# A change to a kernel

A Trainium2 kernel in Tile. Each change is traced through the code before it is run; then its result is given, and at the end why.

## The inputs

From the reference program:

~~~python
D_MODEL = 1024
BATCH = 1
SEQ = 1024
DEPTH = 1
GRID_W = 64
CTX_LEN = 256
EPS = 1e-6
N_MOD = 6
D_RNN = 1024
RG_BLOCKS = 8
RG_BLOCK = D_RNN // RG_BLOCKS
CONV_W = 4
CONV_PAD_L = 2
RG_C = 8.0
MLA_HEADS = 8
QK_NOPE = 64
QK_ROPE = 32
V_HEAD = 64
Q_LORA = 256
KV_LORA = 128
ROPE_BASE = 10000.0
ATTN_SCALE = (QK_NOPE + QK_ROPE) ** -0.5
Q_BLOCK = 128
N_BRANCH = 2
N_EXPERTS = 16
CAPACITY_FACTOR = 2
D_EXPERT = 1024
SPLIT_POINTS = (D_RNN, 2 * D_RNN, 2 * D_RNN + Q_LORA, 2 * D_RNN + Q_LORA + KV_LORA, 2 * D_RNN + Q_LORA + KV_LORA + QK_ROPE)
D_IN = 2 * D_RNN + Q_LORA + KV_LORA + QK_ROPE + N_BRANCH * D_MODEL
kernel_name = "hybrid_rglru_mla_ecmoe_diffusion_layer"
~~~

The reference program's inputs, by name, type and shape:

~~~text
x: float32 [1, 1024, 1024]
c: float32 [1, 1024]
ctx: float32 [1, 256, 1024]
c_ctx: float32 [1024]
w_ada: float32 [1, 1024, 6144]
b_ada: float32 [1, 6144]
g_norm1: float32 [1, 1024]
g_norm2: float32 [1, 1024]
w_in: float32 [1, 1024, 4512]
conv_w: float32 [1, 4, 1024]
conv_b: float32 [1, 1024]
rg_wa: float32 [1, 2, 8, 128, 128]
rg_ba: float32 [1, 2, 1024]
rg_wx: float32 [1, 2, 8, 128, 128]
rg_bx: float32 [1, 2, 1024]
rg_lambda: float32 [1, 2, 1024]
w_rnn_out: float32 [1, 1024, 1024]
g_q_lora: float32 [1, 256]
w_uq: float32 [1, 256, 768]
g_kv_lora: float32 [1, 128]
w_uk: float32 [1, 128, 512]
w_uv: float32 [1, 128, 512]
g_q_nope: float32 [1, 64]
g_q_rope: float32 [1, 32]
g_k_nope: float32 [1, 64]
g_k_rope: float32 [1, 32]
w_mla_out: float32 [1, 512, 1024]
w_o: float32 [1, 1024, 1024]
w_router: float32 [1, 1024, 16]
w_e_gate: float32 [1, 16, 1024, 1024]
w_e_up: float32 [1, 16, 1024, 1024]
w_e_down: float32 [1, 16, 1024, 1024]
~~~

## The kernel

This version passes the check below. Parts that the changes do not touch are left out, as marked.

~~~python
from contextlib import ExitStack
import concourse.bass as bass
import concourse.tile as tile
from concourse import mybir
from concourse._compat import with_exitstack
import concourse._compat as _compat
def _warn_once_fixed(msg, *args, **kwargs):
    kwargs.pop("level", None)
    pass
_compat.warn_once_per_call_stack = _warn_once_fixed
_compat.log.warn_once_per_call_stack = _warn_once_fixed
try:
    import concourse.bass as _b
    _b.log.warn_once_per_call_stack = _warn_once_fixed
except Exception:
    pass
F32 = mybir.dt.float32
F32R = mybir.dt.float32r
I32 = mybir.dt.int32
U32 = mybir.dt.uint32
AF = mybir.ActivationFunctionType
OP = mybir.AluOpType
AX = mybir.AxisListType
P = 128
D = 1024
KD = D // P
SEQ = 1024
NT = SEQ // P
CTX = 256
NCT = CTX // P
TOK = CTX + SEQ
NKT = TOK // P
EPS = 1e-6
HEADS = 8
NOPE = 64
ROPE = 32
HR = ROPE // 2
QD = NOPE + ROPE
KA = QD + 1
VH = 64
QL = 256
KVL = 128
Z2 = QL + KVL + ROPE
SCALE = QD ** -0.5
NE = 16
CAP = 128
C_QKV = 2 * D
C_ZG = 2 * D + Z2
NEG = -3.0e38
PADL = 8
PADR = 120
FIRST = [("w", 0), ("w", 1), ("w", 2), ("w", 3), ("x", 0), ("w", 4), ("x", 1), ("w", 5), ("w", 6), ("w", 7), ("x", 2), ("x", 3)]
@with_exitstack
def layer_kernel(ctx: ExitStack, tc: tile.TileContext, I, rope_tab, out, dbg=None):
    nc = tc.nc
    PSUM = bass.MemoryType.PSUM
    DRAM = bass.MemoryType.DRAM
    def pool(name, **kw):
        return tc.tile_pool(name=name, bufs=1, reuse_waits="tile", **kw)
    x, w_in, w_ada = I["x"][0], I["w_in"][0], I["w_ada"][0]
    consts = ctx.enter_context(tc.tile_pool(name="consts", bufs=1))
    ctx.enter_context(tc.tile_pool(name="padl", bufs=1)).tile([P, PADL], F32, name="padl")
    ctx.enter_context(tc.tile_pool(name="padr", bufs=1, side="right")).tile([P, PADR], F32, name="padr")
    wst = ctx.enter_context(tc.tile_pool(name="wst", bufs=1))
    dram = ctx.enter_context(tc.tile_pool(name="scratch", bufs=1, space=DRAM))
    ps = {}
    def open_psum(name):
        if ps:
            ps["g"].__exit__(None, None, None)
        ps["g"] = pool(name, space=PSUM)
        ps["p"] = ps["g"].__enter__()
    open_psum("ps1")
    def pa(name="pa"):
        return ps["p"].tile([P, 1024], F32, name=name, tag="a", bufs=3)
    def pb(name="pb"):
        return ps["p"].tile([P, 512], F32, name=name, tag="b", bufs=2)
    def split(h, l, src):
        nc.scalar.copy(h, src)
        nc.vector.tensor_tensor(l, src, h.bitcast(F32), OP.subtract)
    def mm3(o, lh, ll, rh, rl, start, stop):
        nc.tensor.matmul(o, lh, rh, start=start, stop=False)
        nc.tensor.matmul(o, lh, rl, start=False, stop=False)
        nc.tensor.matmul(o, ll, rh, start=False, stop=stop)
    def wsplit(src, shape, rt="wr", ht="wh", lt="wl", rb=4, hb=3, lb=3, pl=None, rpl=None):
        pl = pl or wst
        raw = (rpl or pl).tile([P] + shape, F32, name=rt, tag=rt, bufs=rb)
        nc.sync.dma_start(raw, src)
        h = pl.tile([P] + shape, F32R, name=ht, tag=ht, bufs=hb)
        l = pl.tile([P] + shape, F32R, name=lt, tag=lt, bufs=lb)
        split(h, l, raw)
        return h, l
    def krows(w, c0, n):
        return w[:, c0:c0 + n].rearrange("(k p) n -> p k n", p=P)
    def bcast(ap, n):
        return bass.AP(tensor=ap.tensor, offset=ap.offset, ap=[[0, P], [1, n]])
    q_d = dram.tile([HEADS, P, NT, KA], F32, name="q_d")
    k_d = dram.tile([HEADS, P, NKT, KA], F32, name="k_d")
    v_d = dram.tile([HEADS, P, NKT, VH], F32, name="v_d")
    ge_d = dram.tile([KD, P, SEQ], F32, name="ge_d")
    s0_d = dram.tile([KD, P, SEQ], F32, name="s0_d")
    s1_d = dram.tile([KD, P, SEQ], F32, name="s1_d")
    rn_d = dram.tile([KD, P, SEQ], F32, name="rn_d")
    h2_d = dram.tile([SEQ, D], F32, name="h2_d")
    mod_d = dram.tile([4, D], F32, name="mod_d")
    p1c = pool("p1")
    p1 = p1c.__enter__()
    jp = p1.tile([P, P], I32, name="jp")
    nc.gpsimd.iota(jp, pattern=[[1, P]], base=0, channel_multiplier=-1)
    ident = consts.tile([P, P], F32, name="ident")
    nc.vector.tensor_scalar(ident, jp, 0.0, None, op0=OP.is_equal)
    ones = consts.tile([P, 1], F32, name="ones")
    nc.vector.memset(ones, 1.0)
    eps = consts.tile([P, 2], F32, name="eps")
    nc.vector.memset(eps[:, 0:1], EPS)
    nc.vector.memset(eps[:, 1:2], -0.5)
    def rsqrt(ap, shape):
        h = eps[:, 1:2].to_broadcast(shape) if len(shape) == 2 else eps[:, 1:2, None].to_broadcast(shape)
        nc.gpsimd.tensor_tensor(ap, ap, h, OP.pow)
    invn = consts.tile([P, 22], F32, name="invn")
# ... lines 120 to 122 left out
    invq = consts.tile([P, 2, HEADS], F32, name="invq")
    nc.vector.memset(invq[:, 0], 1.0 / (NOPE * SCALE * SCALE))
    nc.vector.memset(invq[:, 1], 1.0 / (ROPE * SCALE * SCALE))
    crow = p1.tile([16, P], F32, name="crow")
    nc.sync.dma_start(crow[0:8, :], I["c"].rearrange("o (k p) -> (o k) p", p=P))
    nc.sync.dma_start(crow[8:16, :], I["c_ctx"].rearrange("(k p) -> k p", p=P))
    warm = pb("warm")
    for _ in range(14):
        nc.tensor.matmul(warm[:, 0:P], ident, ident, start=True, stop=True)
    cp = pb("cp")
    nc.tensor.transpose(cp[:, 0:16], crow, ident[0:16, 0:16])
    sc = consts.tile([P, KD, 2], F32, name="sc")
    nc.scalar.activation(sc.rearrange("p k w -> p w k"), cp[:, 0:16].rearrange("p (w k) -> p w k", w=2), AF.Silu)
    xnp = tc.tile_pool(name="xnp", bufs=1, side="right")
    xn_pool = xnp.__enter__()
    xh = xn_pool.tile([P, KD, TOK], F32R, name="xh")
    xl = xn_pool.tile([P, KD, TOK], F32R, name="xl")
    groups = [(1, [(x, i) for i in range(0, 4)], CTX), (1, [(x, i) for i in range(4, 8)], CTX + 512),
              (0, [(I["ctx"][0], i) for i in range(NCT)], 0)]
    XT, SS = {}, {}
    def load_x(g, js=None):
        if g not in XT:
            SS[g] = p1.tile([P, 8], F32, name="ss", bufs=3)
            XT[g] = []
        for j in js or range(len(groups[g][1])):
            src, i = groups[g][1][j]
            xt = p1.tile([P, D], F32, name="xt", bufs=10)
            nc.sync.dma_start(xt, src[i * P:(i + 1) * P, :])
            XT[g].append(xt)
    def stat_x(g, js=None):
        ss = SS[g]
        js = js or list(range(len(XT[g])))
        for j in js:
            junk = p1.tile([P, D], F32, name="junk", bufs=2)
            if g == 0 or j % 2 == 0:
                nc.scalar.activation(junk, XT[g][j], AF.Square, scale=D ** -0.5, accum_out=ss[:, j:j + 1])
            else:
                nc.vector.scalar_tensor_tensor(junk, XT[g][j], 1.0 / D, XT[g][j], op0=OP.mult, op1=OP.mult,
                                               accum_out=ss[:, j:j + 1])
# ... lines 162 to 164 left out
        for j in js:
            nc.vector.tensor_scalar(XT[g][j], XT[g][j], ss[:, j:j + 1], None, op0=OP.mult)
    modp = [pa("modp") for _ in range(2)]
    macs = p1.tile([P, 2, 512], F32, name="macs")
    def mod_in(k):
        wa = []
        for m in range(2):
            wa.append(p1.tile([P, D], F32, name="wa", tag="wa", bufs=NWA))
# ... lines 173 to 176 left out
        for w in range(2):
            if k == 0:
                nc.vector.tensor_scalar(macs[:, w], wa[1][:, 512:], sc[:, k, w:w + 1], None, op0=OP.mult)
            else:
                nc.vector.scalar_tensor_tensor(macs[:, w], wa[1][:, 512:], sc[:, k, w:w + 1], macs[:, w],
                                               op0=OP.mult, op1=OP.add)
    NWA = 6
    for kind, k in FIRST:
        if kind == "w":
            mod_in(k)
        else:
            load_x(0, [k])
            stat_x(0, [k])
    rows = p1.tile([120, P], F32, name="rows")
    r0 = 0
    RO = {}
    for nm, ap, n in (("g1", I["g_norm1"].rearrange("o (k p) -> (o k) p", p=P), 8),
# ... lines 194 to 202 left out
        r0 += n
    colp = pb("colp")
    nc.tensor.transpose(colp[:, :120], rows, ident[0:120, 0:120])
    colv = consts.tile([P, 120], F32, name="colv")
    nc.vector.tensor_copy(colv, colp[:, :120])
    def col(nm, j, n=1):
        return colv[:, RO[nm] + j:RO[nm] + j + n]
    mo = consts.tile([P, 16, 2], F32, name="mo")
    mrow = [p1.tile([2, D], F32, name="mrow", tag="wa", bufs=NWA) for _ in range(2)]
    for n in range(2):
        nc.scalar.copy(mrow[0][:, n * 512:(n + 1) * 512], modp[0][0:2, n * 512:(n + 1) * 512])
    nc.vector.tensor_copy(mrow[1][:, 0:512], modp[1][0:2, 0:512])
    modc = pb("modc")
    modv = modc[:, 0:32].rearrange("p (d w) -> p d w", w=2)
    for m in range(2):
        for k in range(KD):
            if m == 0 or k < 4:
                nc.tensor.transpose(modv[:, m * KD + k, :], mrow[m][:, k * P:(k + 1) * P], ident[0:2, 0:2])
            else:
                for w in range(2):
                    nc.tensor.matmul(modv[:, m * KD + k, w:w + 1], macs[:, w, (k - 4) * P:(k - 3) * P], ones, start=True, stop=True)
    nc.vector.tensor_tensor(mo, modv, col("bada", 0, 16)[:, :, None].to_broadcast([P, 16, 2]), OP.add)
    A1 = consts.tile([P, KD, 2], F32, name="A1")
# ... lines 226 to 229 left out
    def norm_x(g, ks=range(KD)):
        lat, tiles, off = groups[g]
        w, n = (0 if lat else 1), len(tiles)
        for k in ks:
            pt = pb("pt")
            for j in range(n):
                nc.tensor.transpose(pt[:, j * P:(j + 1) * P], XT[g][j][:, k * P:(k + 1) * P], ident)
            t = p1.tile([P, 512], F32, name="t", bufs=3)
            nc.scalar.activation(t[:, :n * P], pt[:, :n * P], AF.Identity, scale=A1[:, k, w:w + 1], bias=B1[:, k, w:w + 1])
            h = xh[:, k, off:off + n * P]
            nc.vector.tensor_copy(h, t[:, :n * P])
            nc.vector.tensor_tensor(xl[:, k, off:off + n * P], t[:, :n * P], h.bitcast(F32), OP.subtract)
    LT = slice(CTX, TOK)
    items = [(krows(w_in, D + b * P, P), [KD, P]) for b in range(KD)]
    def gate_item(b):
        return ("g", b), [2, 2, P]
    sig_jobs = [(w, b) for b in range(KD) for w in range(2)]
    sig_plan = [1, 1, 1, 2, 1, 1, 2, 3]
    n_early = len(sig_jobs) - sum(sig_plan)
    def sig_item(w, b):
        return krows(w_in, C_ZG + w * D + b * P, P), [KD, P]
    items += [sig_item(*j) for j in sig_jobs[:n_early]]
    items.append((krows(w_in, 0, P), [KD, P]))
# ... lines 253 to 261 left out
    ahead = []
    taken = [0]
    def fetch():
        n = taken[0]
        while len(ahead) < min(n + 1, len(items)):
            src, shape = items[len(ahead)]
            raw = wst.tile([P] + shape, F32, name="wr", tag="wr", bufs=4)
            if isinstance(src, tuple):
                nc.sync.dma_start(raw[:, 0], I["rg_wa"][0, :, src[1]].rearrange("d i j -> i d j"))
                nc.sync.dma_start(raw[:, 1], I["rg_wx"][0, :, src[1]].rearrange("d i j -> i d j"))
            else:
                nc.sync.dma_start(raw, src)
            h = wst.tile([P] + shape, F32R, name="wh", tag="wh", bufs=3)
            l = wst.tile([P] + shape, F32R, name="wl", tag="wl", bufs=3)
            if len(ahead) < NFIRST:
                nc.scalar.copy(h, raw)
                nc.gpsimd.tensor_tensor(l, raw, h.bitcast(F32), OP.subtract)
            else:
                split(h, l, raw)
            ahead.append((h, l))
    def nextw(shape):
        n = taken[0]
        assert items[n][1] == shape, (items[n], shape)
        taken[0] = n + LOOK
        fetch()
        taken[0] = n + 1
        return ahead[n]
    LOOK = 2
    NFIRST = 3
    MP2, N2 = 1, 0
    def zhalf(dst, h, l, n, ks=range(KD)):
        sl = slice(CTX + n * 512, CTX + (n + 1) * 512)
        for k in ks:
            mm3(dst[:, n * 512:(n + 1) * 512], h[:, k, :], l[:, k, :], xh[:, k, sl], xl[:, k, sl], k == 0, k == KD - 1)
    def zblock(dst, ctx_dst=None):
        h, l = nextw([KD, P])
        for n in range(2):
            zhalf(dst, h, l, n)
        if ctx_dst is not None:
            for k in range(KD):
                mm3(ctx_dst, h[:, k, :], l[:, k, :], xh[:, k, 0:CTX], xl[:, k, 0:CTX], k == 0, k == KD - 1)
    taken[0] = NFIRST - 1
    fetch()
    taken[0] = 0
    load_x(1)
    load_x(2)
    first = []
    LOOK = 1
    for j in range(NFIRST):
        h, l = nextw([KD, P])
        first.append((pa("z1"), h, l))
    for k in range(KD):
        norm_x(0, [k])
        for j in range(2):
            zhalf(*first[j], 0, [k])
    stat_x(1)
    zhalf(*first[2], 0)
    norm_x(1)
    stat_x(2)
    norm_x(2)
    LOOK = 2
    p1c.__exit__(None, None, None)
    steps = list(range(4 * KD))
    cur_pool = []
    def mpool():
        return cur_pool[-1]
    macc = {}
    def mod_step(j):
        m, k = divmod(j, KD)
        if k == 0:
            macc[m] = mpool().tile([P, D], F32, name="acc", bufs=1)
            nc.gpsimd.memset(macc[m], 0.0)
            nc.sync.dma_start(macc[m][0:1, :], I["b_ada"][:, (2 + m) * D:(3 + m) * D])
        acc = macc[m]
        raw = wst.tile([P, D], F32, name="wr", tag="wr", bufs=4)
        nc.sync.dma_start(raw, w_ada[k * P:(k + 1) * P, (2 + m) * D:(3 + m) * D])
        nc.vector.scalar_tensor_tensor(acc, raw, sc[:, k, 0:1], acc, op0=OP.mult, op1=OP.add)
        if k == KD - 1:
            row = mpool().tile([1, D], F32, name="g", tag="sg", bufs=1)
            mp = pa("mp")
            for n in range(2):
                sl = slice(n * 512, (n + 1) * 512)
                nc.tensor.matmul(mp[0:1, sl], ones, acc[:, sl], start=True, stop=True)
            nc.scalar.copy(row, mp[0:1, :])
            nc.sync.dma_start(mod_d[m:m + 1, :], row)
    with pool("p2") as p2:
        wqh = p2.tile([P, KD, Z2], F32R, name="wqh")
        wql = p2.tile([P, KD, Z2], F32R, name="wql")
        for j in range(4):
            raw = wst.tile([P, 2, Z2], F32, name="wr", tag="wr", bufs=4)
            nc.sync.dma_start(raw, w_in[2 * j * P:(2 * j + 2) * P, C_QKV:C_QKV + Z2].rearrange("(k p) n -> p k n", p=P))
            split(wqh[:, 2 * j:2 * j + 2], wql[:, 2 * j:2 * j + 2], raw)
        uq = [p2.tile([P, 2, HEADS * QD], F32R, name=f"uq{j}") for j in range(2)]
        for j in range(2):
            raw = wst.tile([P, HEADS * QD], F32, name="wr", tag="wr", bufs=4)
            nc.sync.dma_start(raw, I["w_uq"][0, j * P:(j + 1) * P, :])
            split(uq[0][:, j], uq[1][:, j], raw)
        ukv = [p2.tile([P, 2, 512], F32R, name=f"ukv{j}") for j in range(2)]
        raw = wst.tile([P, 2, 512], F32, name="wr", tag="wr", bufs=4)
# ... lines 361 to 363 left out
        gl = p2.tile([P, Z2], F32, name="gl")
# ... lines 365 to 367 left out
        p2.tile([P, 136], F32, name="pad2")
        gq = p2.tile([P, QD], F32, name="gq")
        nc.sync.dma_start(gq[:, 0:NOPE], bcast(I["g_q_nope"], NOPE))
        nc.sync.dma_start(gq[:, NOPE:QD], bcast(I["g_q_rope"], ROPE))
        gk = p2.tile([P, NOPE], F32, name="gk")
        nc.sync.dma_start(gk, bcast(I["g_k_nope"], NOPE))
        rt = p2.tile([P, NT, 2, HR], F32, name="rt")
        nc.sync.dma_start(rt, rope_tab.rearrange("(t p) w r -> p t w r", p=P))
        def rope(dst1, dst2, x1, x2, cs, sn, shape):
            tmp = p2.tile([P, 2, HEADS, HR], F32, name="rtmp", bufs=1)
            a, b = (tmp[:, j] if len(shape) == 3 else tmp[:, j, 0] for j in range(2))
            nc.vector.tensor_tensor(a, x1, sn, OP.mult)
            nc.vector.tensor_tensor(b, x2, sn, OP.mult)
            nc.vector.tensor_tensor(dst1, x1, cs, OP.mult)
            nc.vector.tensor_tensor(dst1, dst1, b, OP.subtract)
            nc.vector.tensor_tensor(dst2, x2, cs, OP.mult)
            nc.vector.tensor_tensor(dst2, dst2, a, OP.add)
        def zq(i):
            lat = i >= NCT
            c0 = 0 if lat else QL
            zp = pb("zq")
            for k in range(KD):
                mm3(zp[:, c0:Z2], xh[:, k, i * P:(i + 1) * P], xl[:, k, i * P:(i + 1) * P],
                    wqh[:, k, c0:], wql[:, k, c0:], k == 0, k == KD - 1)
            st = p2.tile([P, 40], F32, name="st", bufs=3)
            sq = p2.tile([P, HEADS * QD], F32, name="sq", bufs=1)
            segs = [(0, 0, QL), (1, QL, KVL), (2, QL + KVL, ROPE)][0 if lat else 1:]
            for j, o, n in segs:
                nc.scalar.activation(sq[:, 0:n], zp[:, o:o + n], AF.Square, accum_out=st[:, j:j + 1])
# ... lines 397 to 400 left out
            zn = p2.tile([P, Z2], F32, name="zn", bufs=2)
            for j, o, n in segs:
                nc.vector.scalar_tensor_tensor(zn[:, o:o + n], zp[:, o:o + n], st[:, j:j + 1], gl[:, o:o + n],
                                               op0=OP.mult, op1=OP.mult)
            return zn, st
        def qkv(i, zn, st, then):
            lat = i >= NCT
            t = i - NCT
            tp = pb("tp")
            m0 = 0 if lat else 2
            for m in range(m0, 3):
                nc.tensor.transpose(tp[:, m * P:(m + 1) * P], zn[:, m * P:(m + 1) * P], ident)
            zh = p2.tile([P, 3, P], F32R, name="zh", bufs=1)
            zl = p2.tile([P, 3, P], F32R, name="zl", bufs=1)
            split(zh[:, m0:3], zl[:, m0:3], tp[:, m0 * P:3 * P].rearrange("p (m t) -> p m t", t=P))
            nzp = then()
            sq = p2.tile([P, HEADS * QD], F32, name="sq", bufs=1)
            kv = pa("kv")
            for j in range(2):
                mm3(kv[:, j * 512:(j + 1) * 512], zh[:, 2], zl[:, 2], ukv[0][:, j], ukv[1][:, j], True, True)
# ... lines 421 to 425 left out
            kf = p2.tile([P, HEADS, KA], F32, name="kf", bufs=2)
# ... lines 427 to 431 left out
            if lat:
                kr = p2.tile([P, ROPE], F32, name="kr", bufs=2)
# ... lines 434 to 437 left out
            vf = p2.tile([P, 512], F32, name="vf", bufs=1)
            nc.scalar.copy(vf, kv[:, 512:1024])
            nc.sync.dma_start(v_d[:, :, i, :].rearrange("h p d -> p h d"), vf.rearrange("p (h d) -> p h d", d=VH))
            if not lat:
                return nzp
            qp = pa("qp")
            for n in range(2):
                for k in range(2):
# ... lines 446 to 448 left out
            sq2 = p2.tile([P, HEADS * QD], F32, name="sq", bufs=1)
# ... lines 450 to 456 left out
            qf = p2.tile([P, HEADS, KA], F32, name="qf", bufs=2)
# ... lines 458 to 466 left out
            qr = p2.tile([P, HEADS, ROPE], F32, name="qr", bufs=1)
# ... lines 468 to 472 left out
            nc.sync.dma_start(q_d[:, :, t, :].rearrange("h p d -> p h d"), qf)
            return nzp
        def fill_block(dst, fn, zz=None):
            if zz is None:
                zz = pa("z1")
                zblock(zz)
            g = p2.tile([P, SEQ], F32, name="g", tag="sg", bufs=1)
            nc.scalar.activation(g, zz, fn)
            nc.sync.dma_start(dst, g)
        cur_pool.append(p2)
        order = list(range(NCT, NKT)) + list(range(NCT))
        fill = [(ge_d[b], AF.Gelu_apprx_tanh) for b in range(KD)]
        fill += [((s0_d, s1_d)[w][b], AF.Sigmoid) for w, b in sig_jobs[:n_early]]
        zhalf(*first[0], 1)
        zp = zq(order[0])
        for f in first[1:]:
            zhalf(*f, 1)
        for zz, _, _ in first:
            fill_block(*fill.pop(0), zz)
        for j, i in enumerate(order):
            zp = qkv(i, *zp, lambda: zq(order[j + 1]) if j + 1 < len(order) else None)
            if fill:
                fill_block(*fill.pop(0))
            for _ in range(MP2):
                if steps and steps[0] < N2:
                    mod_step(steps.pop(0))
    p3c = pool("p3")
    p3 = p3c.__enter__()
    if True:
        p4c = None
        def sig_block(dst, mid=None):
            zz = pa("zg")
            zblock(zz)
            if mid:
                mid()
            if p4c:
                sg = wst.tile([P, SEQ], F32, name="wr", tag="wr", bufs=4)
            else:
                sg = p3.tile([P, SEQ], F32, name="sg", tag="sg", bufs=1)
            nc.scalar.activation(sg, zz, AF.Sigmoid)
            nc.sync.dma_start(dst, sg)
        def conv_part(b):
            zc, zz = pb("z0c"), pa("z0")
            zblock(zz, zc[:, 0:CTX])
            xr = p3.tile([P, TOK], F32, name="xr", bufs=2)
            for o, src, n in ((0, zc, CTX), (CTX, zz, SEQ)):
                nc.scalar.activation(xr[:, o:o + n], src[:, 0:n], AF.Identity, scale=col("cw", 16 + b), bias=col("cb", b))
                for k in (0, 1, 3):
                    lo, hi = max(0, 2 - k), min(n, n + 2 - k)
                    nc.vector.scalar_tensor_tensor(xr[:, o + lo:o + hi], src[:, lo + k - 2:hi + k - 2], col("cw", 8 * k + b),
                                                   xr[:, o + lo:o + hi], op0=OP.mult, op1=OP.add)
            xrh = p3.tile([P, TOK], F32R, name="xrh", bufs=2)
            xrl = p3.tile([P, TOK], F32R, name="xrl", bufs=2)
            return xr, xrh, xrl
        def lru_part(b, xr, xrh, xrl):
            gh, gl_ = nextw([2, 2, P])
            gates = []
            for d in range(2):
                for g, bn in ((0, "ba"), (1, "bx")):
                    gc, gz = pb("gc"), pa("gz")
                    for n in range(2):
                        sl = slice(CTX + n * 512, CTX + (n + 1) * 512)
                        mm3(gz[:, n * 512:(n + 1) * 512], gh[:, g, d], gl_[:, g, d], xrh[:, sl], xrl[:, sl], True, True)
                    mm3(gc[:, 0:CTX], gh[:, g, d], gl_[:, g, d], xrh[:, 0:CTX], xrl[:, 0:CTX], True, True)
                    r = p3.tile([P, TOK], F32, name=("r", "i")[g], bufs=2)
                    bias = col(bn, d * 8 + b)
                    nc.scalar.activation(r[:, CTX:], gz, AF.Sigmoid, bias=bias)
                    nc.scalar.activation(r[:, 0:CTX], gc[:, 0:CTX], AF.Sigmoid, bias=bias)
                    gates.append(r)
            av, vv = [], []
            for d in range(2):
                v = p3.tile([P, TOK], F32, name="vv", bufs=2)
                nc.scalar.activation(v, gates[2 * d], AF.Tanh, scale=p8[:, d * 8 + b:d * 8 + b + 1])
                vv.append(v)
            for d in range(2):
                r, gi = gates[2 * d:2 * d + 2]
                a = p3.tile([P, TOK], F32, name="av", bufs=2)
                nc.scalar.activation(a, r, AF.Exp, scale=m8[:, d * 8 + b:d * 8 + b + 1])
                nc.vector.tensor_tensor(r, a, a, OP.mult)
                nc.vector.scalar_tensor_tensor(vv[d], r, 1.0, vv[d], op0=OP.add, op1=OP.mult)
                nc.gpsimd.tensor_tensor(gi, gi, xr, OP.mult)
                av.append(a)
            def rest():
                for d in range(2):
                    r, gi = gates[2 * d:2 * d + 2]
                    a, v = av[d], vv[d]
                    nc.scalar.activation(v, v, AF.Sqrt)
                    nc.vector.tensor_tensor(gi, gi, v, OP.mult)
                    if d == 0:
                        nc.vector.tensor_tensor_scan(r, a, gi, 0.0, OP.mult, OP.add)
                    else:
                        nc.vector.tensor_tensor_scan(r[:, 0:CTX][:, ::-1], a[:, 0:CTX][:, ::-1], gi[:, 0:CTX][:, ::-1],
                                                     0.0, OP.mult, OP.add)
                        nc.vector.tensor_tensor_scan(r[:, LT][:, ::-1], a[:, LT][:, ::-1], gi[:, LT][:, ::-1],
                                                     r[:, 0:1], OP.mult, OP.add)
                hf, hb = gates[0], gates[2]
                ge = p3.tile([P, SEQ], F32, name="ge", bufs=1)
                nc.sync.dma_start(ge, ge_d[b])
                nc.vector.tensor_tensor(hf[:, LT], hf[:, LT], hb[:, LT], OP.add)
                nc.vector.tensor_tensor(ge, ge, hf[:, LT], OP.mult)
                nc.sync.dma_start(rn_d[b], ge)
            return rest
        rh, rl = [], []
        def load_rn(n=None):
            for k in range(len(rh), n or min(len(rh) + 2, KD - 1)):
                t = wst.tile([P, SEQ], F32, name="wr", tag="wr", bufs=4)
                nc.sync.dma_start(t, rn_d[k])
                rh.append(p4.tile([P, SEQ], F32R, name=f"rh{k}"))
                rl.append(p4.tile([P, SEQ], F32R, name=f"rl{k}"))
                split(rh[k], rl[k], t)
        jobs = sig_jobs[n_early:]
        cur_pool.append(p3)
        with tc.manual_schedule(engines={mybir.EngineType.Activation}):
            nxt = conv_part(0)
            sp = consts.tile([P, 8, 16], F32, name="sp")
            lam = col("lam", 0, 16)
            nlam, mag, z, s, s2, p_, p8, m8 = (sp[:, j] for j in range(8))
            nc.vector.tensor_scalar(nlam, lam, -1.0, None, op0=OP.mult)
            nc.vector.tensor_tensor(mag, lam, nlam, OP.max)
# ... lines 592 to 603 left out
            nc.vector.tensor_scalar(m8, p_, -8.0, None, op0=OP.mult)
            split(nxt[1], nxt[2], nxt[0])
            for b in range(KD):
                cur = nxt
                if b + 1 < KD:
                    nxt = conv_part(b + 1)
                rest = lru_part(b, *cur)
                if b + 1 < KD:
                    split(nxt[1], nxt[2], nxt[0])
                for n in range(sig_plan[b]):
                    w, bb = jobs.pop(0)
                    if b == KD - 1 and n == 1:
                        assert not steps
                        p3c.__exit__(None, None, None)
                        p4c = pool("p4")
                        p4 = p4c.__enter__()
                    sig_block((s0_d, s1_d)[w][bb], rest if n == 0 else load_rn if b == KD - 1 else None)
                    for _ in range(4):
                        if steps:
                            mod_step(steps.pop(0))
            load_rn(KD)
    xnp.__exit__(None, None, None)
    wr = consts.tile([P, KD, NE], F32, name="wrt")
    nc.sync.dma_start(wr, krows(I["w_router"][0], 0, NE))
    mrow = p4.tile([16, P], F32, name="mrow2")
    nc.sync.dma_start(mrow, mod_d[1:3, :].rearrange("m (k p) -> (m k) p", p=P))
    mc_p = pb("mc")
    nc.tensor.transpose(mc_p[:, 0:16], mrow, ident[0:16, 0:16])
    mc = p4.tile([P, 2, KD], F32, name="mc")
    nc.vector.tensor_copy(mc, mc_p[:, 0:16].rearrange("p (m k) -> p m k", m=2))
    nc.vector.scalar_tensor_tensor(mc[:, 1], mc[:, 1], 1.0, col("g2", 0, 8), op0=OP.add, op1=OP.mult)
    lb_p = pb("lb")
    for k in range(KD):
        nc.tensor.matmul(lb_p[:, 0:NE], mc[:, 0, k:k + 1].to_broadcast([P, P]), wr[:, k, :], start=(k == 0), stop=(k == KD - 1))
    lb = consts.tile([P, NE], F32, name="lb")
# ... lines 639 to 643 left out
    for e in range(2):
        for nm, val in (("h", 1.0), ("l", 0.0)):
            v = p5.tile([P, NKT, P], F32R, name=f"v{nm}{e}")
            vt[nm, e] = v
            o = slice(VH, P) if e == 0 else slice(0, VH)
            nc.vector.tensor_scalar(v[:, :, o], ident[:, None, 0:VH].to_broadcast([P, NKT, VH]), 0.0, val,
                                    op0=OP.mult, op1=OP.add)
    QT, dn, PR = {}, {}, {}
    FULL = (0, 5)
    vf = []
    for e in range(2):
        v = p5.tile([P, len(FULL), P], F32, name=f"vf{e}")
        nc.gpsimd.memset(v[:, :, slice(VH, P) if e == 0 else slice(0, VH)], 1.0)
        vf.append(v)
    pmt = ["b"]
    def pm1(name):
        return ps["p"].tile([P, 512], F32, name=name, tag=pmt[0], bufs=2 if pmt[0] == "b" else 3)
    def load_head(h):
        kraw = p5.tile([P, 1024], F32, name="kraw", bufs=2)[:, 0:NKT * KA].rearrange("p (t d) -> p t d", d=KA)
        nc.sync.dma_start(kraw, k_d[h])
        qraw = p5.tile([P, 896], F32, name="qraw", bufs=2)[:, 0:NT * KA].rearrange("p (t d) -> p t d", d=KA)
        nc.sync.dma_start(qraw, q_d[h])
        vraw = p5.tile([P, NKT, VH], F32, name="vraw", bufs=2)
        nc.sync.dma_start(vraw, v_d[h])
        PR[h] = (qraw, kraw, vraw)
    def head_ops(h):
        e = h % 2
        qraw, kraw, vraw = PR.pop(h)
        qh = p5.tile([KA, SEQ], F32R, name="qh", bufs=2)
        ql = p5.tile([KA, SEQ], F32R, name="ql", bufs=2)
        kh = p5.tile([KA, TOK], F32R, name="kh", bufs=2)
        kl = p5.tile([KA, TOK], F32R, name="kl", bufs=2)
        mx = p5.tile([P, 64], F32, name="mx", bufs=2)[:, 0:4 * NT].rearrange("p (g t) -> p g t", t=NT)
        QT[h] = (qh, ql, kh, kl, mx)
        o = slice(0, VH) if e == 0 else slice(VH, P)
        def tr(src, n0, n1, dh, dl):
            def f():
                tp = pm1("qkt")
                for t in range(n0, n1):
                    nc.tensor.transpose(tp[0:KA, (t - n0) * P:(t - n0 + 1) * P], src[:, t, :], ident)
                split(dh[:, n0 * P:n1 * P], dl[:, n0 * P:n1 * P], tp[0:KA, 0:(n1 - n0) * P])
            return f
        def tv():
            nc.scalar.copy(vt["h", e][:, :, o], vraw)
            nc.gpsimd.tensor_tensor(vt["l", e][:, :, o], vraw, vt["h", e][:, :, o].bitcast(F32), OP.subtract)
            for n, kt in enumerate(FULL):
                nc.gpsimd.tensor_copy(vf[e][:, n, o], vraw[:, kt, :])
        def pmx(t, g):
            def f():
                pm = pm1("pm")
                nc.tensor.matmul(pm[:, 0:320], qh[:, t * P:(t + 1) * P], kh[:, g * 320:(g + 1) * 320],
                                 start=True, stop=True)
                nc.vector.tensor_reduce(mx[:, g, t:t + 1], pm[:, 0:320], axis=AX.X, op=OP.max)
            return f
        def fin(n):
            def f():
                tt = slice(4 * n, 4 * n + 4)
                nc.vector.tensor_tensor(mx[:, 0:2, tt], mx[:, 0:2, tt], mx[:, 2:4, tt], OP.max)
                nc.vector.tensor_tensor(mx[:, 0, tt], mx[:, 0, tt], mx[:, 1, tt], OP.max)
                mr = pm1("mr")
                for t in range(4):
                    nc.tensor.transpose(mr[0:1, t * P:(t + 1) * P], mx[:, 0, 4 * n + t:4 * n + t + 1], ident)
                nc.scalar.activation(qh[0:1, n * 512:(n + 1) * 512], mr[0:1, :], AF.Copy, scale=-1.0)
            return f
        slots = [[] for _ in range(4 * NKT)]
        k03, q03, k47, k89, q47 = (tr(*a) for a in ((kraw, 0, 4, kh, kl), (qraw, 0, 4, qh, ql), (kraw, 4, 8, kh, kl),
# ... lines 710 to 715 left out
        slots[36].append(fin(1))
        return slots
    load_head(0)
    load_head(1)
    pre = [f for fs in head_ops(0) for f in fs]
    for b in range(KD):
        h, l = nextw([KD, P])
        po = pa("ro")
        for k in range(KD):
            for n in range(2):
                sl = slice(n * 512, (n + 1) * 512)
                mm3(po[:, sl], h[:, k], l[:, k], rh[k][:, sl], rl[k][:, sl], k == 0, k == KD - 1)
        sg = p4.tile([P, SEQ], F32, name="s0", bufs=1)
        nc.sync.dma_start(sg, s0_d[b])
        nc.vector.tensor_tensor(sg, po, sg, OP.mult)
        nc.sync.dma_start(s0_d[b], sg)
        for _ in range(len(pre) if b == KD - 1 else max(0, 7 * (b - 1))):
            if pre:
                pre.pop(0)()
    p4c.__exit__(None, None, None)
    atp = pool("atp")
    at_pool = atp.__enter__()
    ath = at_pool.tile([P, 4, SEQ], F32R, name="ath")
    atl = at_pool.tile([P, 4, SEQ], F32R, name="atl")
    p6ac = pool("p6a")
    p6a = p6ac.__enter__()
    with pool("p5a") as p5a:
        def scores(h, kt, side=None):
            qh, ql, kh, kl, _ = QT[h]
            ks = slice(kt * P, (kt + 1) * P)
            pr = p5a.tile([P, SEQ], F32, name="pr", bufs=3)
            for n in range(2):
                if side:
                    side(n)
                sp_ = ps["p"].tile([P, 512], F32, name="s", bufs=3)
# ... lines 751 to 753 left out
            if kt in FULL:
                return pr, None
            ph = p5a.tile([P, SEQ], F32R, name="ph", bufs=2)
            pl = p5a.tile([P, SEQ], F32R, name="pl", bufs=2)
            split(ph, pl, pr)
            return ph, pl
        def finish(h, po):
            e, j = h % 2, h // 2
            if e == 0:
                dn["n"] = p5a.tile([P, SEQ], F32, name="num", bufs=1)
                dn["d"] = p5a.tile([P, SEQ], F32, name="den", bufs=1)
            num, den = dn["n"], dn["d"]
            no, do = (slice(0, VH), slice(VH, P)) if e == 0 else (slice(VH, P), slice(0, VH))
            for n in range(2):
                sl = slice(n * 512, (n + 1) * 512)
# ... lines 769 to 774 left out
        def norm_step():
            j, num, den, sl = norm.pop(0)
            nc.vector.reciprocal(den[:, sl], den[:, sl])
            nc.gpsimd.tensor_tensor(num[:, sl], num[:, sl], den[:, sl], OP.mult)
            split(ath[:, j, sl], atl[:, j, sl], num[:, sl])
        open_psum("ps5")
        pmt[0] = "pm"
        steps = [(h, kt) for h in range(HEADS) for kt in range(NKT)]
        with tc.manual_schedule(engines={mybir.EngineType.PE}):
            nxt = scores(0, 0)
            for i, (h, kt) in enumerate(steps):
                ph, pl = nxt
                if kt == 0:
                    po = [ps["p"].tile([P, 512], F32, name="po", bufs=2) for _ in range(2)]
                    ops = head_ops(h + 1) if h + 1 < HEADS else [[]] * (4 * NKT)
                    if h + 2 < HEADS:
                        load_head(h + 2)
                def side(n):
                    for f in ops[4 * kt + n]:
                        f()
                if i + 1 < len(steps):
                    nxt = scores(*steps[i + 1], side)
                else:
                    side(0)
                    side(1)
                for n in range(2):
                    side(2 + n)
                    sl = slice(n * 512, (n + 1) * 512)
                    if pl is None:
                        nc.tensor.matmul(po[n], vf[h % 2][:, FULL.index(kt)], ph[:, sl], start=kt == 0, stop=kt == NKT - 1)
                    else:
                        mm3(po[n], vt["h", h % 2][:, kt], vt["l", h % 2][:, kt], ph[:, sl], pl[:, sl], kt == 0, kt == NKT - 1)
                if norm and kt > 1:
# ... lines 808 to 818 left out
    NME, NMA, NWR = 12, 18, 4
    xring, raws, used = [], [], [0]
    def load_raw():
# ... lines 822 to 824 left out
        if m < NME:
            pl, tg, nb = xring[0]
        elif m < NME + 2 or m >= NME + NMA + 2:
            pl, tg, nb = wst, "wr", 4
        else:
            pl, tg, nb = xring[1]
        raw = pl.tile([P, D], F32, name=tg, tag=tg, bufs=nb)
# ... lines 832 to 834 left out
    def split_raw():
        n = len(pairs)
        while len(raws) <= n:
            load_raw()
        h = wst.tile([P, D], F32R, name="wh", tag="wh", bufs=3)
        l = wst.tile([P, D], F32R, name="wl", tag="wl", bufs=3)
        split(h, l, raws[n])
        pairs.append((h, l))
    open_psum("ps6")
    aff = consts.tile([P, 4, 2, NE], F32, name="aff")
    with pool("p6b", side="right") as p6b, pool("p6", side="right") as p6:
        def merged():
            return [p6.tile([P, KD, 512], F32R, name=nm, tag=nm, bufs=1) for nm in ("mh", "ml")]
        mh, ml = merged()
        bc = {}
        for m in range(3):
            bc[m] = p6.tile([P, D], F32, name=f"bc{m}")
            nc.sync.dma_start(bc[m], bcast(mod_d[m], D))
        g2b = p6.tile([P, D], F32, name="h2", bufs=2)
        nc.sync.dma_start(g2b, bcast(I["g_norm2"], D))
        nc.vector.scalar_tensor_tensor(bc[2], bc[2], 1.0, g2b, op0=OP.add, op1=OP.mult)
        for hf in range(2):
# ... lines 857 to 859 left out
            for bb in range(KD // 2):
                h, l = nextw([4, 2 * P])
                po = pa("mo")
                for u in range(2):
                    ws = slice(u * P, (u + 1) * P)
                    for k in range(4):
                        mm3(po[:, u * 512:(u + 1) * 512], h[:, k, ws], l[:, k, ws], ath[:, k, ts], atl[:, k, ts], k == 0, k == 3)
                for u in range(2):
                    b = 2 * bb + u
                    a0 = p6a.tile([P, 512], F32, name="a0", bufs=4)
                    nc.sync.dma_start(a0, s0_d[b][:, ts])
                    s1 = p6a.tile([P, 512], F32, name="s1", bufs=4)
                    nc.sync.dma_start(s1, s1_d[b][:, ts])
                    nc.vector.tensor_tensor(s1, po[:, u * 512:(u + 1) * 512], s1, OP.mult)
                    nc.vector.tensor_tensor(s1, s1, a0, OP.add)
                    split(mh[:, b], ml[:, b], s1)
            if hf == 1:
                p6ac.__exit__(None, None, None)
                atp.__exit__(None, None, None)
                p7e = tc.tile_pool(name="p7e", bufs=1, reuse_waits="tile")
# ... lines 880 to 883 left out
            for n in range(2):
# ... lines 885 to 891 left out
                if n == 0:
                    lg = pa("lg")
                for t in range(4):
                    tt = hf * 4 + t
                    po = pb("xo")
                    for k in range(KD):
                        h, l = wo[k // 2]
                        mm3(po, mh[:, k, t * P:(t + 1) * P], ml[:, k, t * P:(t + 1) * P], h[:, k % 2], l[:, k % 2],
                            k == 0, k == KD - 1)
                    if n == 0:
                        xx = p6.tile([P, D], F32, name="xx", bufs=4)
                        nc.sync.dma_start(xx, x[tt * P:(tt + 1) * P, :])
                        xt.append(xx)
                        stt.append(consts.tile([P, 8], F32, name="st6", bufs=5))
                    xx, st = xt[t], stt[t]
                    tmp = p6.tile([P, 512], F32, name="xtmp", bufs=2)
                    nc.vector.tensor_tensor(tmp, po, bc[0][:, ns], OP.mult)
                    nc.vector.tensor_tensor(xx[:, ns], xx[:, ns], tmp, OP.add)
                    tp = pa("xnt")
                    for k in range(4):
                        nc.tensor.transpose(tp[:, k * P:(k + 1) * P], xx[:, n * 512 + k * P:n * 512 + (k + 1) * P], ident)
                    xnt = p6.tile([P, 512], F32, name="xnt", bufs=2)
# ... lines 914 to 932 left out
                    h2 = p6.tile([P, D], F32, name="h2", bufs=2)
# ... lines 934 to 937 left out
    gcol = consts.tile([P, NE], F32, name="gcol")
    icol = consts.tile([P, NE], I32, name="icol")
    with pool("p7a", side="right") as p7a, pool("p7", side="right") as p7:
        xring.append((p7a, "ma", NMA))
        bc5 = p7.tile([P, D], F32, name="bc5")
        nc.sync.dma_start(bc5, bcast(mod_d[3], D))
        VT = ("hdh", "hdl", "y", "silu")
        ap_ = pb("affT")
        for c in range(4):
            nc.tensor.transpose(ap_[0:32, c * P:(c + 1) * P], aff[:, c].rearrange("p h e -> p (h e)"), ident)
        Vs = [p7.tile([32, 512], F32, name=f"V{j}", tag=VT[j], bufs=1) for j in range(3)]
        vals = p7.tile([32, CAP], F32, name="vals")
        idx = p7.tile([32, CAP], U32, name="idx")
        pk = p7.tile([32, 4, CAP], F32, name="pk", tag=VT[3], bufs=1)
        sl4 = p7.tile([P, 4, 32], F32, name="sl4")
        V = Vs[0]
        nc.vector.tensor_copy(V, ap_[0:32, :])
        for r in range(CAP // 8):
            v8 = vals[:, 8 * r:8 * r + 8]
            nc.vector.max(v8, V)
            W = V
            if r + 1 < CAP // 8:
                V2 = Vs[(r + 1) % 3]
                nc.vector.match_replace(V2, v8, V, NEG)
                V = V2
# ... lines 963 to 967 left out
        nc.vector.tensor_copy(pk[:, 3], idx[:, ::-1])
        sp4 = pb("sel")
        for j in range(4):
            nc.tensor.transpose(sp4[:, j * 32:(j + 1) * 32], pk[:, j], ident[0:32, 0:32])
# ... lines 972 to 974 left out
        msk = consts.tile([P, NE], F32, name="msk")
# ... lines 976 to 980 left out
        XR, XG, G, H, HT = {}, {}, {}, {}, {}
        out_rows = out[0]
        def wk(nm, e, k):
            assert worder[used[0]] == (nm, e, k)
            used[0] += 1
            while len(pairs) < used[0]:
                split_raw()
            return pairs[used[0] - 1]
        def tsplit(src, nm):
            nb = 2 if nm == "xg" else 1
            hh = p7.tile([P, KD, P], F32R, name=nm + "h", tag=nm + "h", bufs=nb)
            ll = p7.tile([P, KD, P], F32R, name=nm + "l", tag=nm + "l", bufs=nb)
            for n in range(2):
                tp = pb(nm + "t")
                for k in range(4):
                    kk = 4 * n + k
                    nc.tensor.transpose(tp[:, k * P:(k + 1) * P], src[:, kk * P:(kk + 1) * P], ident)
                split(hh[:, 4 * n:4 * n + 4], ll[:, 4 * n:4 * n + 4], tp.rearrange("p (k t) -> p k t", t=P))
            return hh, ll
        def gather(e):
            XR[e] = xg = p7.tile([P, D], F32, name="xg", tag="xg", bufs=1)
            nc.gpsimd.indirect_dma_start(out=xg, out_offset=None, in_=h2_d,
                                         in_offset=bass.IndirectOffsetOnAxis(ap=icol[:, e:e + 1], axis=0))
        def proj(nm, e, op_, mid=None, km=KD - 2):
            po = pa(nm)
            for k in range(KD):
                if k == km and mid:
                    mid()
                h, l = wk(nm, e, k)
                for n in range(2):
                    sl = slice(n * 512, (n + 1) * 512)
                    mm3(po[:, sl], op_[0][:, k], op_[1][:, k], h[:, sl], l[:, sl], k == 0, k == KD - 1)
            return po
        def split_xg(e):
            XG[e] = tsplit(XR.pop(e), "xg")
        def split_hid(e):
            HT[e] = tsplit(H.pop(e), "hd")
        def gate(e):
            po = proj("w_e_gate", e, XG[e], (lambda: split_hid(e - 1)) if e else None)
            s = p7.tile([P, D], F32, name="silu", tag="silu", bufs=1)
            nc.scalar.activation(s, po, AF.Silu)
            G[e] = s
        def up(e):
            po = proj("w_e_up", e, XG[e], (lambda: split_xg(e + 1)) if e + 1 < NE else None)
            hid = G.pop(e)
            nc.vector.tensor_tensor(hid, po, hid, OP.mult)
            H[e] = hid
        def down(e):
            if e + 1 == NE:
                split_hid(e)
            po = proj("w_e_down", e, HT.pop(e))
            y = p7.tile([P, D], F32, name="y", tag="y", bufs=1)
            nc.vector.scalar_tensor_tensor(y, po, gcol[:, e:e + 1], bc5, op0=OP.mult, op1=OP.mult)
            nc.gpsimd.indirect_dma_start(out=out_rows, out_offset=bass.IndirectOffsetOnAxis(ap=icol[:, e:e + 1], axis=0),
                                         in_=y, in_offset=None, compute_op=OP.add)
# ... lines 1036 to 1047 left out
_INS = ["x", "c", "ctx", "c_ctx", "w_ada", "b_ada", "g_norm1", "g_norm2", "w_in", "conv_w", "conv_b", "rg_wa", "rg_ba",
        "rg_wx", "rg_bx", "rg_lambda", "w_rnn_out", "g_q_lora", "w_uq", "g_kv_lora", "w_uk", "w_uv", "g_q_nope",
        "g_q_rope", "g_k_nope", "g_k_rope", "w_mla_out", "w_o", "w_router", "w_e_gate", "w_e_up", "w_e_down"]
def _rope_table():
    import numpy as _np
    rows = _np.repeat(_np.arange(SEQ // 64, dtype=_np.float32), 64)
    cols = _np.tile(_np.arange(64, dtype=_np.float32), SEQ // 64)
    n = ROPE // 4
    inv = (_np.float32(10000.0) ** (-_np.arange(n, dtype=_np.float32) / _np.float32(n))).astype(_np.float32)
    ang = _np.concatenate([rows[:, None] * inv, cols[:, None] * inv], axis=-1).astype(_np.float32)
    return _np.ascontiguousarray(_np.stack([_np.cos(ang), _np.sin(ang)], axis=1).astype(_np.float32))
def kernel(**inputs):
# ... lines 1060 to 1066 left out
    for name in _INS:
        a = _np.ascontiguousarray(inputs[name])
        arrays[f"in_{name}_dram"] = a
        args[name] = nc.dram_tensor(f"in_{name}_dram", a.shape, _mybir.dt.from_np(a.dtype), kind="ExternalInput").ap()
    tab = _rope_table()
    arrays["rope_dram"] = tab
    rope = nc.dram_tensor("rope_dram", tab.shape, _mybir.dt.float32, kind="ExternalInput").ap()
    out = nc.dram_tensor("out_0_dram", (1, SEQ, D), _mybir.dt.float32, kind="ExternalOutput").ap()
# ... lines 1075 to 1079 left out
~~~

## The check

Each version is built for the chip and then run in the instruction-level simulator with its race detector on. The run must end, and the outputs must be finite and agree with the reference within bounds. A version can fail by a data race, a semaphore race, a deadlock, NaN or inf, wrong values, a read of memory that it has not written, or a refusal by the build. The simulator fills memory that was never written with NaN and refuses most reads of bytes that still belong to an earlier tile. Tile gives a tile its slot at its first write; tiles of one tag take their slots in the order in which the code first writes them, while other ready work may be reordered; a deadlock over slots is found when the kernel is built. The race detector takes semaphore waits and drains, with what follows from them, as order. Queue order serves between TensorE's matmuls and transposes, except in the row-tile case below; on another engine it does not order a compute instruction's write after an earlier compute instruction's read, whatever the distance. It also counts as data races, when nothing orders them, two engines on one PSUM bank and 32-partition quadrant, reads included; two matmuls from different row tiles of one tiling mode into one bank and quadrant; and two Pool instructions in which different Q7 cores both read or both write the same 16 partitions, the cores being counted from each operand's start partition. A wait on an engine's compute instruction covers its earlier compute instructions. Most reads of SBUF or PSUM bytes last written under another tensor's name are refused, padding included.

## Change 1, to the kernel above

~~~diff
--- before.py
+++ after.py
@@ -279,16 +279,21 @@
             else:
                 split(h, l, raw)
             ahead.append((h, l))
-    def nextw(shape):
+    def nextw(shape, look=None):
         n = taken[0]
         assert items[n][1] == shape, (items[n], shape)
-        taken[0] = n + LOOK
+        taken[0] = n + (LOOK if look is None else look)
         fetch()
         taken[0] = n + 1
         return ahead[n]
+    def look_ahead():
+        n = taken[0]
+        taken[0] = n - 1 + LOOK
+        fetch()
+        taken[0] = n
     LOOK = 2
     NFIRST = 3
-    MP2, N2 = 1, 0
+    MP2, N2 = 4, 4 * KD
     def zhalf(dst, h, l, n, ks=range(KD)):
         sl = slice(CTX + n * 512, CTX + (n + 1) * 512)
         for k in ks:
@@ -337,7 +342,7 @@
         nc.sync.dma_start(raw, w_ada[k * P:(k + 1) * P, (2 + m) * D:(3 + m) * D])
         nc.vector.scalar_tensor_tensor(acc, raw, sc[:, k, 0:1], acc, op0=OP.mult, op1=OP.add)
         if k == KD - 1:
-            row = mpool().tile([1, D], F32, name="g", tag="sg", bufs=1)
+            row = acc[0:1, :]
             mp = pa("mp")
             for n in range(2):
                 sl = slice(n * 512, (n + 1) * 512)
@@ -496,13 +501,24 @@
             for _ in range(MP2):
                 if steps and steps[0] < N2:
                     mod_step(steps.pop(0))
+    assert not steps
+    open_psum("ps3")
+    def pz(name):
+        return ps["p"].tile([P, 1024], F32, name=name, tag="z", bufs=2)
     p3c = pool("p3")
     p3 = p3c.__enter__()
     if True:
         p4c = None
-        def sig_block(dst, mid=None):
-            zz = pa("zg")
-            zblock(zz)
+        def sig_mm(look=None):
+            zz = pz("zg")
+            h, l = nextw([KD, P], look)
+            for n in range(2):
+                for k in range(0, KD, 2):
+                    zhalf(zz, h, l, n, (k, k + 1))
+                    yield zz
+        def sig_block(dst, mid=None, mm=None):
+            for zz in mm or sig_mm():
+                pass
             if mid:
                 mid()
             if p4c:
@@ -512,7 +528,7 @@
             nc.scalar.activation(sg, zz, AF.Sigmoid)
             nc.sync.dma_start(dst, sg)
         def conv_part(b):
-            zc, zz = pb("z0c"), pa("z0")
+            zc, zz = ps["p"].tile([P, 512], F32, name="z0c", bufs=1), pz("z0")
             zblock(zz, zc[:, 0:CTX])
             xr = p3.tile([P, TOK], F32, name="xr", bufs=2)
             for o, src, n in ((0, zc, CTX), (CTX, zz, SEQ)):
@@ -526,24 +542,27 @@
             return xr, xrh, xrl
         def lru_part(b, xr, xrh, xrl):
             gh, gl_ = nextw([2, 2, P])
-            gates = []
+            gates, vv = [], []
+            zg = sig_mm(1)
             for d in range(2):
                 for g, bn in ((0, "ba"), (1, "bx")):
-                    gc, gz = pb("gc"), pa("gz")
+                    gc = ps["p"].tile([P, 512], F32, name="gc", bufs=1)
+                    gz = ps["p"].tile([P, 1024], F32, name="gz", bufs=1)
                     for n in range(2):
                         sl = slice(CTX + n * 512, CTX + (n + 1) * 512)
                         mm3(gz[:, n * 512:(n + 1) * 512], gh[:, g, d], gl_[:, g, d], xrh[:, sl], xrl[:, sl], True, True)
                     mm3(gc[:, 0:CTX], gh[:, g, d], gl_[:, g, d], xrh[:, 0:CTX], xrl[:, 0:CTX], True, True)
-                    r = p3.tile([P, TOK], F32, name=("r", "i")[g], bufs=2)
+                    next(zg)
+                    r = p3.tile([P, TOK], F32, name=("r", "i")[g], bufs=3 - g)
                     bias = col(bn, d * 8 + b)
                     nc.scalar.activation(r[:, CTX:], gz, AF.Sigmoid, bias=bias)
                     nc.scalar.activation(r[:, 0:CTX], gc[:, 0:CTX], AF.Sigmoid, bias=bias)
                     gates.append(r)
-            av, vv = [], []
-            for d in range(2):
                 v = p3.tile([P, TOK], F32, name="vv", bufs=2)
                 nc.scalar.activation(v, gates[2 * d], AF.Tanh, scale=p8[:, d * 8 + b:d * 8 + b + 1])
                 vv.append(v)
+            look_ahead()
+            av = []
             for d in range(2):
                 r, gi = gates[2 * d:2 * d + 2]
                 a = p3.tile([P, TOK], F32, name="av", bufs=2)
@@ -571,7 +590,7 @@
                 nc.vector.tensor_tensor(hf[:, LT], hf[:, LT], hb[:, LT], OP.add)
                 nc.vector.tensor_tensor(ge, ge, hf[:, LT], OP.mult)
                 nc.sync.dma_start(rn_d[b], ge)
-            return rest
+            return rest, zg
         rh, rl = [], []
         def load_rn(n=None):
             for k in range(len(rh), n or min(len(rh) + 2, KD - 1)):
@@ -582,7 +601,7 @@
                 split(rh[k], rl[k], t)
         jobs = sig_jobs[n_early:]
         cur_pool.append(p3)
-        with tc.manual_schedule(engines={mybir.EngineType.Activation}):
+        with tc.manual_schedule(engines={mybir.EngineType.Activation, mybir.EngineType.PE}):
             nxt = conv_part(0)
             sp = consts.tile([P, 8, 16], F32, name="sp")
             lam = col("lam", 0, 16)
@@ -607,21 +626,19 @@
                 cur = nxt
                 if b + 1 < KD:
                     nxt = conv_part(b + 1)
-                rest = lru_part(b, *cur)
+                rest, zg = lru_part(b, *cur)
                 if b + 1 < KD:
                     split(nxt[1], nxt[2], nxt[0])
                 for n in range(sig_plan[b]):
                     w, bb = jobs.pop(0)
                     if b == KD - 1 and n == 1:
-                        assert not steps
                         p3c.__exit__(None, None, None)
                         p4c = pool("p4")
                         p4 = p4c.__enter__()
-                    sig_block((s0_d, s1_d)[w][bb], rest if n == 0 else load_rn if b == KD - 1 else None)
-                    for _ in range(4):
-                        if steps:
-                            mod_step(steps.pop(0))
+                    sig_block((s0_d, s1_d)[w][bb], rest if n == 0 else load_rn if b == KD - 1 else None,
+                              zg if n == 0 else None)
             load_rn(KD)
+    open_psum("ps4")
     xnp.__exit__(None, None, None)
     wr = consts.tile([P, KD, NE], F32, name="wrt")
     nc.sync.dma_start(wr, krows(I["w_router"][0], 0, NE))
~~~

### Trace

1. The diff, hunk by hunk.
 - `nextw` takes `look`; `look_ahead()` is new; `MP2, N2` go from 1, 0 to 4, 32. This touches the `wr`/`wh`/`wl` tags, and `mod_step` moves into p2.
 - In `mod_step`, `row` becomes `acc[0:1, :]`, so the [1, D] tile of tag `sg` goes.
 - After p2: `assert not steps`, `open_psum("ps3")`, `pz` (tag `z`, 2 bufs of 4 KiB).
 - `sig_mm` is a generator; `sig_block` takes it as `mm`.
 - `conv_part` uses `z0c` (1 buf) and `pz`.
 - `lru_part`: `gc` and `gz` have 1 buf each, `next(zg)` follows each gate, `r` has 3 bufs, Tanh moves up, then `look_ahead()`. It returns `rest, zg`.
 - PE joins the manual schedule; the `mod_step` calls in the last loop go; `open_psum("ps4")` follows the block.

2. PSUM space. ps3 holds `z` 2 × 4096, `z0c` 2048, `gc` 2048, `gz` 4096, which is 16384 B: all 8 banks and no more. Every tile is whole banks, and each matmul output is 512 or 256 fp32 wide inside one bank. ps1 and ps4 hold `a` 3 × 4096 plus `b` 2 × 2048, also 16384. Does anything ask for `a` or `b` while ps3 is open? `mod_step` uses `pa("mp")`, but `assert not steps` stands before ps3 opens. `load_rn` uses no PSUM. `pb("mc")`, `pb("lb")`, `pa("ro")` and `pm1` come after ps4 opens, and `ps["g"]` is then ps4 for the exit at ps5.

3. Step count. `order` has NKT = 10 entries, and 4 calls each give room for 40. `steps` has 32 and every value is below N2 = 32, so it is empty after the eighth trip. The assert holds.

4. `row = acc[0:1, :]`. At k = 7 two matmuls read all of `acc` into `mp[0:1]`; then `nc.scalar.copy(row, mp[0:1, :])` writes row 0 of `acc`, then the DMA reads it. Could the copy overtake the second matmul? The copy reads both halves of `mp`, so it depends on both matmuls, which are the readers of row 0. The next `acc` (1 buf) begins with the gpsimd memset of the whole tile, which waits for the release of the old one, its DMA included. The `b_ada` DMA overlaps that memset and is ordered after it by the tracked dependency. Legal on each engine: ScalarE reads PSUM and writes SBUF.

5. SBUF in p2, now with `acc`. Bytes per partition: wqh+wql 26624, uq 12288, ukv 8192, gl 1664, pad2 544, gq 384, gk 256, rt 1024, rtmp 1024, st 480, sq 3072, zn 3328, zh+zl 3072, kf 6208, kr 256, vf 2048, qf 6208, qr 1024, g 4096, acc 4096: 85888. wst is 16384 + 12288 + 12288 = 40960; xh+xl 81920; pads 32 + 480. Sum 209280. Printed consts in 32 B units: ident 512, ones 32, eps 32, invn 96, invq 64, sc 64, colv 480, mo 128, A1 64, B1 64, sp 512, wrt 512, lb 64, aff 512, st6 160, gcol, icol and msk 192: 3488. Total 212768, against about 212,800 after the descriptor scratch, which the Trainium skill gives as about 208 KiB usable. Slack is only some tens of bytes by this count. For comparison p1 is xt 40960, wa 24576, junk 8192, t 6144, macs 4096, jp, crow and rows 1536, ss 96 = 85600, so p2 is now 288 B above a level that already fits. Left-out lines in p2 and consts could hold further tiles, so the sum fits by the printed lines only; a residual risk.

6. SBUF in p3. xr 10240, xrh+xrl 20480, r 15360, i, vv and av 30720, ge 4096, sg 4096: 84992, below p1's 85600. `acc` is no longer there.

7. Order of weights. Uses run conv0, conv1, gate0, sig, conv2, gate1, sig, and so on. The generator calls `nextw` at the first `next(zg)`, after the gate's `nextw` and before anything else, so the sequence is the old one. The left-out part of `items` is not affected.

8. Would a fetch inside the gates lock up? ACT is in program order, and `split` puts an ACT copy into the slot of the item three back. Number conv0 = 0. `nextw` of gate0 (n = 2) fetches through item 4, whose `wh` slot was item 1's (conv1), with its matmuls already emitted. `next(zg)` at n = 3 with look 1 sets taken to 4 and needs `len(ahead)` of 5, already met: no fetch. `look_ahead()`: n = 4, taken 5, fetches item 5 into gate0's slot, after all four gates are emitted; taken returns to 4. Had that copy come at the first `next`, it would have stood ahead of sigmoids that the gates need; `look=1` closes this. conv2 (n = 4) fetches 6 into the slot of item 3 (the sig), finished by `sig_block` earlier. At b = 7, gate7 fetches into the slot of the last sig of b = 6, also emitted.

9. PE in order, `gz` with one buffer. Gate 2's matmuls wait for gate 1's Sigmoid. Within the same trip, ACT before that Sigmoid holds only copies and conv Identity work whose inputs are emitted earlier. Tanh for d = 0 stands before gates 3 and 4 and waits for a `vv` slot of block b−1, freed by `gi*v` in `rest` of b−1, emitted in the previous trip and fed by an earlier Sqrt. `r` with 3 bufs takes r(b,0), r(b,1); old holders end in `rest` as well. No wait points forward.

10. `z` slots. Allocation: conv0, conv1, zg0, conv2, zg1. zg0 takes conv0's slot, whose Identity and vector reads precede the split that the gates consume. conv2 takes conv1's, read in its own `conv_part`. At b = 3: conv4, zg3, sig, conv5; the second sig takes conv4's slot and conv5 takes zg3's, freed by a Sigmoid already emitted. No `z` tile is opened while zg is half done.

11. Accumulation. `zhalf(zz, h, l, n, (k, k+1))` starts at k = 0 and stops at k = 7; four yields complete n = 0 inside the gates, four more complete n = 1 in `sig_block`. Gate groups with start in between lie in `gz` and `gc` banks. The Trainium skill states that the clearing matmul touches only the bank of its output, so the open sum in zg's bank survives. A generator object is truthy, so `mm or sig_mm()` uses it, and `zz` is bound after the loop.

12. Reads of unwritten bytes: `gc` and `z0c` are read in 0:256, as written; `gz` and `zz` in full after both halves. `mod_d` rows are written in p2 and read after.

13. Weighing. The sharpest deadlock candidate, the weight copy among the gates, is closed by `look=1` with `look_ahead()`. The riskiest new access is the write of `acc` row 0, closed by its dependence on `mp`. What stays open is SBUF in p2, with little to spare by the printed lines. The forecast is a pass, with a build refusal for space as the likeliest alternative.

Verdict before the run: it passes the check (chance of passing: 77 in 100).

### Result

The version passed the check. It also gave the right result on a Trainium2 chip.

## Why change 1 passed

A near version deadlocked:

~~~text
DeadlockException: Deadlock detected!
Tile ge_3009 (needed by I-3010, InstDMACopy from kernel.py::583) is waiting for a slot of tag 'ge' (without tag= or offset=, a tile's tag is its name) of pool 'p3' (bufs=1); all of that tag's slots are held by ge_2769.
Tile wh_2649 (needed by I-2651, InstTensorCopy from kernel.py::78) is waiting for a slot of tag 'wh' (without tag= or offset=, a tile's tag is its name) of pool 'wst' (bufs=3); all of that tag's slots are held by wh_2426, wh_2541, wh_2630.
[cut]
~~~

From that version to this one:

~~~diff
--- before.py
+++ after.py
@@ -280,11 +280,16 @@
                 split(h, l, raw)
             ahead.append((h, l))
-    def nextw(shape):
+    def nextw(shape, look=None):
         n = taken[0]
         assert items[n][1] == shape, (items[n], shape)
-        taken[0] = n + LOOK
+        taken[0] = n + (LOOK if look is None else look)
         fetch()
         taken[0] = n + 1
         return ahead[n]
+    def look_ahead():
+        n = taken[0]
+        taken[0] = n - 1 + LOOK
+        fetch()
+        taken[0] = n
     LOOK = 2
     NFIRST = 3
@@ -505,7 +510,7 @@
     if True:
         p4c = None
-        def sig_mm():
+        def sig_mm(look=None):
             zz = pz("zg")
-            h, l = nextw([KD, P])
+            h, l = nextw([KD, P], look)
             for n in range(2):
                 for k in range(0, KD, 2):
@@ -539,5 +544,5 @@
             gh, gl_ = nextw([2, 2, P])
             gates, vv = [], []
-            zg = sig_mm()
+            zg = sig_mm(1)
             for d in range(2):
                 for g, bn in ((0, "ba"), (1, "bx")):
@@ -557,4 +562,5 @@
                 nc.scalar.activation(v, gates[2 * d], AF.Tanh, scale=p8[:, d * 8 + b:d * 8 + b + 1])
                 vv.append(v)
+            look_ahead()
             av = []
             for d in range(2):
~~~

The place most easily broken is the weight prefetch inside the gates. Activation and PE run in program order there, `gz` and `gc` have one buffer each, and `wh`/`wl` three.

With conv0 as item 0, gate0 is item 2 and the first sigmoid block item 3. `zg = sig_mm(1)` makes `nextw` at n = 3 set `taken[0]` to 4. It needs five entries in `ahead`, which gate0's `nextw` already made, so no `split` copy lands among the gates. `look_ahead()` comes after all four gates and both Tanh; only then is item 5 split, into gate0's slot.

The near version called `nextw` with LOOK = 2 at the first `next(zg)`. That emitted item 5's `nc.scalar.copy(h, raw)` ahead of gate 1's Sigmoid. The copy waits for the slot of gate0's weights, which all four gates read. Gates 2 to 4 wait for `gz`, freed by Sigmoids behind the copy: a cycle.

The message fits: an `InstTensorCopy` needs a `wh` slot, with all three held. That gate0's tile is among the holders is likely, since the message names no owner. The `ge` line is likely a consequence. The rule comes from the code and the slot message: in-order Activation must not meet a copy whose slot later gates free, when those gates wait on Activation work behind the copy.

The trace in hindsight. The forecast was right. Step 8 decided it: "Had that copy come at the first `next`, it would have stood ahead of sigmoids that the gates need; `look=1` closes this." The near version's deadlock shows that fault. Step 9 supplies the other half, `gz` with one buffer.

One label in step 5 is wrong: it lists `B1` among the printed consts, but the line that defines `B1` is left out, so its 64 B are an assumption. With that assumption, recounted: ps3 16384 B; 8 × 4 = 32 steps; p2 85888, p1 85600, p3 84992, consts 3488, total 212768.

Step 5 left open what the left-out lines in p2 and consts allocate; the passing build settles that SBUF fits. The result also bears out step 4, the write into row 0 of `acc`.

To carry over. When matmuls are interleaved into a block whose Activation and PE order is fixed, check whether the helper that takes the next weights also emits a prefetch copy, and whether that copy's slot is freed only by matmuls that wait on Activation work behind it.
